# A change to a kernel

A Trainium2 kernel in raw Bass. Each change is traced through the code before it is run; then its result is given, and at the end why.

## The inputs

From the reference program:

~~~python
D_MODEL = 1024
BATCH = 1
SEQ = 512
DEPTH = 2
DEC_BATCH = 8
DEC_SEQ = 1
PAST_LEN = 4096
PAGE_SIZE = 128
ML_HEADS = 4
ML_DH = 128
ML_W = ML_HEADS * ML_DH
GLA_HEADS = 4
GLA_DK = 64
GLA_DV = 128
GLA_KW = GLA_HEADS * GLA_DK
GLA_VW = GLA_HEADS * GLA_DV
GLA_RANK = 16
GLA_TAU = 16.0
POOL_GROUPS = 4
POOL_GDIM = 128
POOL_W = POOL_GROUPS * POOL_GDIM
POOL_WINDOWS = (2, 4, 8, 16)
POOL_BUF = 15
N_BRANCH = 3
CHUNK = 64
D_FF = 2816
N_EXPERTS = 8
TOP_K = 2
D_FF_EXPERT = 1408
N_DENSE = (DEPTH + 1) // 2
N_MOE = DEPTH // 2
EPS = 1e-6
NEG = -1e30
IN_SPLITS = (ML_W, ML_W, ML_W, ML_HEADS, ML_HEADS, ML_W,
             GLA_KW, GLA_KW, GLA_VW, GLA_RANK, GLA_VW,
             POOL_W, N_BRANCH * D_MODEL)
D_IN = sum(IN_SPLITS)
kernel_name = 'hybrid_mlstm_gla_pool_decoder_step'
~~~

The reference program's inputs, by name, type and shape:

~~~text
x_prompt: float32 [1, 512, 1024]
x_sample: float32 [8, 1, 1024]
state_mlstm_C: float32 [2, 8, 4, 128, 128]
state_mlstm_n: float32 [2, 8, 4, 128]
state_mlstm_m: float32 [2, 8, 4]
state_gla_S: float32 [2, 8, 4, 64, 128]
state_pool_buf: float32 [2, 8, 15, 512]
norm1_g: float32 [2, 1024]
w_in: float32 [2, 1024, 7192]
mlstm_if_bias: float32 [2, 2, 4]
mlstm_norm_g: float32 [2, 512]
gla_gate_w: float32 [2, 16, 256]
gla_gate_b: float32 [2, 256]
gla_norm_g: float32 [2, 512]
pool_w: float32 [2, 4, 128, 128]
pool_scale: float32 [2, 512]
w_branch: float32 [2, 3, 512, 1024]
w_out: float32 [2, 1024, 1024]
norm2_g: float32 [2, 1024]
ffn_wg: float32 [1, 1024, 2816]
ffn_wu: float32 [1, 1024, 2816]
ffn_wd: float32 [1, 2816, 1024]
router_w: float32 [1, 1024, 8]
moe_wg: float32 [1, 8, 1024, 1408]
moe_wu: float32 [1, 8, 1024, 1408]
moe_wd: float32 [1, 8, 1408, 1024]
final_norm_g: float32 [1024]
~~~

## The kernel

This version passes the check below. Parts that the changes do not touch are left out, as marked.

~~~python
from contextlib import ExitStack
import numpy as np
import concourse.bass as bass
from concourse import mybir
F32 = mybir.dt.float32
F32R = mybir.dt.float32r
ALU = mybir.AluOpType
ACT = mybir.ActivationFunctionType
AX = mybir.AxisListType
P = 128
DEPTH = 2
D = 1024
KT = D // P
NP_TOK, NS_TOK = 512, 8
T = NP_TOK + NS_TOK
HALF = T // 2
TT = NP_TOK // P
H = 4
# ... lines 19 to 62 left out
C_ID, C_ONE, C_NEG, C_KEEP, C_SEL, C_INV, C_IOTA = 0, 128, 256, 384, 512, 1024, 1088
# ... lines 64 to 67 left out
class Steps:
    def __init__(self, sem, **phases):
        self.sem, self.end, n = sem, {}, 0
# ... lines 71 to 74 left out
    def after(self, name, rep=0):
        return rep * self.total + self.end[name]
# ... lines 77 to 80 left out
    before = sum(place(m) == place(n) for m in range(n + 1))
    a_turn = range(MOE0, MOE0 + S_JOB) if n >= MOE0 else range(FF_TURN)
    return 16 * before + j * (16 * sum(place(m) == place(n) for m in a_turn))
def turn(n):
# ... lines 85 to 91 left out
def token_tile(tt):
    return slice(tt * P, (tt + 1) * P)
def branch_out(k):
    return O_BRANCH + k - 2 * H
def decoder(nc, slabs, x_in, vectors, if_bias, gate_w, pool_w, consts, ml_m0, ml_n0, ml_C0,
# ... lines 97 to 99 left out
    def sb(name, shape, dt=F32, where=ctx):
        return where.enter_context(nc.sbuf_tensor(name, shape, dt))
    def sem(name):
        return ctx.enter_context(nc.semaphore(name))
    ps = ctx.enter_context(nc.psum_tensor("ps", [P, 8, 512], F32))
# ... lines 105 to 119 left out
    ident = con[:, C_ID:C_ID + P]
    ones = con[:, C_ONE:C_ONE + P]
    neg_mask = con[:, C_NEG:C_NEG + P]
    keep_mask = con[:, C_KEEP:C_KEEP + P]
    select = con[0:H, C_SEL:C_SEL + H * P].rearrange("k (r c) -> k r c", c=P)
# ... lines 125 to 129 left out
    head_half = con[:, C_HM:C_HM + 2]
    mix, early, late = ExitStack(), ExitStack(), ExitStack()
    br = sb("br", [P, 12, T], where=mix)
    gla_in = ExitStack()
    gq = sb("gq", [P, 2, T], where=gla_in)
    gk = sb("gk", [P, 2, T], where=gla_in)
    gv = sb("gv", [P, H, T], where=gla_in)
    gla_in.close()
    pa = sb("pa", [P, 2, NP_TOK], where=early)
    pd = sb("pd", [P, T], where=early)
    pw = sb("pw", [P, 4, P], where=early)
    ext = sb("ext", [P, 4, NS_TOK, 16], where=early)
    pred = sb("pred", [P, NS_TOK], where=early)
    sb("rest_of_gv", [P, (4 + H) * T - 2 * NP_TOK - T - 2 * 4 * P - NS_TOK], where=early)
    q = sb("q", [P, H, T], where=early)
    k = sb("k", [P, H, T], where=early)
    v = sb("v", [P, H, T], where=early)
    row_i = sb("row_i", [H, T], where=early)
    row_f = sb("row_f", [H, T], where=early)
# ... lines 149 to 154 stand in the diff
    m_s0 = sb("m_s0", [H, NS_TOK], where=early)
    m_new = sb("m_new", [H, NS_TOK], where=early)
    m_inter = sb("m_inter", [H, NS_TOK], where=early)
    ea = sb("ea", [P, 2, NS_TOK], where=early)
    gla_mem, gla_a, gla_b, gla_c = ExitStack(), ExitStack(), ExitStack(), ExitStack()
    qz = sb("qz", [P, H, T], where=gla_mem)
    la = sb("la", [P, 2, T], where=gla_a)
    gvt = sb("gvt", [P, TT, H * P], where=gla_a)
    gkt = sb("gkt", [P, TT, 256], where=gla_a)
    ge = sb("ge", [P, 3, 2, TT], where=gla_a)
    S = sb("S", [P, 2, P], where=gla_a)
    gla_i = ExitStack()
    glr = sb("glr", [16, T], where=gla_i)
    ggw = sb("ggw", [16, 256], where=gla_i)
    gla_i.close()
    dec = sb("dec", [P, 2, T], where=gla_b)
    gla_b.close()
    att = sb("att", [P, H, P], where=gla_c)
    S_in = sb("S_in", [P, 2, P], where=gla_c)
    Ut = sb("Ut", [P, 2, P], where=gla_c)
    gv8 = sb("gv8", [NS_TOK, H, P], where=gla_c)
    gla_c.close()
    gla_a.close()
    gd = ExitStack()
    Ss = sb("Ss", [P, 2, NS_TOK, P], where=gd)
    vb = sb("vb", [P, 2, NS_TOK, P], where=gd)
    gd.close()
# ... lines 182 to 192 stand in the diff
    n_row = sb("n_row", [1, H * P], where=ml_mem)
    ml_mem.close()
    samp = ExitStack()
    Cs = sb("Cs", [P, 2, NS_TOK, P], where=samp)
    kb = sb("kb", [P, 2, NS_TOK, P], where=samp)
    qb = sb("qb", [P, 2, NS_TOK, P], where=samp)
    sb("end_of_n_row", [P, NS_TOK], where=samp)
    n_s0 = sb("n_s0", [NS_TOK, H, P], where=samp)
    kq8 = sb("kq8", [NS_TOK, 2, H, P], where=samp)
    den8 = sb("den8", [NS_TOK, 3, H], where=samp)
    rec_b = sb("rec_b", [P, NS_TOK, H], where=samp)
    num8 = sb("num8", [P, NS_TOK], where=samp)
    vs8 = sb("vs8", [P, H, NS_TOK], where=samp)
    samp.close()
    early.close()
    br_hi = sb("br_hi", [P, 12, T], F32R, where=late)
    br_lo = sb("br_lo", [P, 12, T], F32R, where=late)
    mixed = sb("mixed", [P, KT, T], where=late)
# ... lines 211 to 269 left out
    arrived = [sem(f"arrived{i}") for i in range(RAW)]
    hi_ready, lo_ready = sem("hi_ready"), sem("lo_ready")
    slab_done = sem("slab_done")
    first_out_done = sem("first_out_done")
    emptied = [sem("emptied0"), sem("emptied1")]
    vectors_in = sem("vectors_in")
    squared, squares_used, ssq_ready = sem("squared"), sem("squares_used"), sem("ssq_ready")
    rs_steps, rs_col_steps = sem("rs_steps"), sem("rs_col_steps")
    mixed_hi_ready, mixed_lo_ready = sem("mixed_hi_ready"), sem("mixed_lo_ready")
    small_scaled, gate_scaled = sem("small_scaled"), sem("gate_scaled")
    gain_diag_ready, gain_row_ps, gain_row_ready = sem("gain_diag"), sem("gain_row_ps"), sem("gain_row")
    small_copied = sem("small_copied")
    act_scaled, gate_done = sem("act_scaled"), sem("gate_done")
    h_hi_ready, h_lo_ready = sem("h_hi_ready"), sem("h_lo_ready")
    ggw_in, m0_in, n0_in = sem("ggw_in"), sem("m0_in"), sem("n0_in")
    S_in_s, C_in, pool_loaded = [sem("S_in_s0"), sem("S_in_s1")], [sem("C_in0"), sem("C_in1")], sem("pool_loaded")
    st_S, st_C, st_nm, st_Cs, st_ns, st_Ss, st_pu, st_y, st_keep = (
        sem(n) for n in ("st_S", "st_C", "st_nm", "st_Cs", "st_ns", "st_Ss", "st_pu", "st_y", "st_keep"))
    g = Steps(sem("gla"), loga_pe=1, y=2, abs=2, exp=1, ln=1, loga=1, scan=8, diff=8, clip=1, e=5,
# ... lines 289 to 298 stand in the diff
    kq_rows_stored, den_stored, rec_in = sem("kq_rows_stored"), sem("den_stored"), sem("rec_in")
    kb_in, qb_in = [sem("kb_in0"), sem("kb_in1")], [sem("qb_in0"), sem("qb_in1")]
    pool_phases = {"ext": 1}
    for gi in range(4):
        pool_phases[f"w{gi}"] = 3 * (gi + 1) + 5
        pool_phases[f"mm{gi}"] = 1
        pool_phases[f"y{gi}"] = 1
    po = Steps(sem("pool"), **pool_phases)
    hn_n, hn_sq, hn_ssq = sem("head_normed"), sem("head_squared"), sem("head_ssq")
    hn_ln, hn_rs = sem("head_ln"), sem("head_rs")
    gated, br_hi_ready, br_lo_ready = sem("gated"), sem("br_hi_ready"), sem("br_lo_ready")
    gate_sig, mix_steps = sem("gate_sig"), sem("mix_steps")
    gate_stored = [sem("gate_stored0"), sem("gate_stored1")]
    gate_in = [sem(f"gate_in{i}") for i in range(GATE_PLACES)]
    sig_ready, act_hi, act_lo = sem("sig_ready"), sem("act_hi"), sem("act_lo")
    rt = Steps(sem("routing"), logits=1, turn=1, lt=2, cmp=2, tie=1, rank=1, sum=1, picks=3, mask=1,
               counted=1, pass1=1, pass2=1, pass3=1, ends=1, first=1, base=1, slot=1, prod=1, sumslot=1,
               index=1, past=1, expert=1, tables=3)
    wt = Steps(sem("shares"), norm=1, mx=1, sub=1, exp=1, tot=1, rtot=1, prob=1, mine=1, p2=1, two=1, rtwo=1,
# ... lines 318 to 342 left out
    def qkvu(i):
        return ((q, k, v)[i // H][:, i % H] if i < 3 * H else br[:, 8 + i - 3 * H])
    def gate_back(l, k):
        at = N_GATES * l + k
# ... lines 347 to 349 left out
        if S_BRANCH <= i < S_OUT:
            mp, s = divmod(i - S_BRANCH, 3)
            at = l * LAYER1 + S_BRANCH + 3 * mp
            if s > 0:
                two = slabs[at:at + 2, :, 4 * (s - 1):4 * s]
                return two.rearrange("n p k c -> p n k c")
            return slabs[at + 2]
        first_merge = Z_MO + 2 * H
        if first_merge <= i < S_BRANCH:
            mp, at = divmod(i - first_merge, 6)
            return slabs[l * LAYER1 + first_merge + 6 * mp + (4, 5, 0, 2, 1, 3)[at]]
        return slabs[n]
    def gate_kept(l, k):
        return gate_stored[k % 2], 16 * (N_GATES // 2 * l + k // 2 + 1)
    def split_whole(n, j=0):
        return lo_ready, rests(n, j)
    def out_ps(o):
        return ps[:, 2 * (o % 2):2 * (o % 2) + 2, 0:HALF]
    def gathered_ps(b):
# ... lines 369 to 374 stand in the diff
        return hg[:, :, CAP * lo + P:CAP * (lo + 1)].rearrange("p (b a) c -> p a b c", a=2)
    def tile_rows(i):
        return P if i < 4 else NS_TOK
    def pair(i):
        return 6 if i % 2 == 0 else 2
    def gain_of(r):
        return vec[:, r // 2, (V_N1, V_N2)[r % 2]:][:, 0:KT]
    def halves(ap):
        return ap.rearrange("p (a b) -> p a b", a=2)
    def mixers_done(l):
        return ((po.sem, po.after("y3", l)), (st_S, 16 * (l + 1)), (st_Ss, 32 * (l + 1)),
                (st_C, 16 * H * (l + 1)), (st_nm, 48 * (l + 1)), (st_Cs, 16 * H * (l + 1)),
                (st_ns, 16 * (l + 1)))
    @block.sync
    def _(sp):
        sp.dma_start(vec[:], vectors).then_inc(vectors_in, 16)
        def load(n):
            if n >= RAW:
                sp.wait_ge(*split_whole(slab_before(n)))
# ... lines 394 to 433 left out
    def _(pool):
# ... lines 435 to 439 left out
        def pool_average(l, gi):
            w, tt_op = WINDOWS[gi], nc.gpsimd.tensor_tensor
            src, shift = br[:, 8 + gi, 0:NP_TOK], 1
# ... lines 443 to 451 left out
            step(tt_op(pd[:, 0:NP_TOK], pd[:, 0:NP_TOK], br[:, 8 + gi, 0:NP_TOK], ALU.subtract))
# ... lines 453 to 458 left out
            step(tt_op(pd[:, NP_TOK:T], pred[:], br[:, 8 + gi, NP_TOK:T], ALU.subtract))
            steps[0] += 2
            pool.wait_ge(po.sem, po.after(f"y{gi}", l))
        for l in range(DEPTH):
# ... lines 463 to 472 left out
            pool.wait_ge(gc.sem, gc.after("ns", TT * l + TT - 1))
            for j in range(2):
                pool.dma_start(Ss[:, j], gla_S0[l, j]).then_inc(S_in_s[j], 16)
                for half in range(2):
                    own = v_rows[l, 2 * j + half].rearrange("b e -> (b e)").unsqueeze(0)
                    pool.dma_start(vb[64 * half:64 * half + 64, j].rearrange("p b e -> p (b e)"),
                                   own.to_broadcast([64, NS_TOK * P])).then_inc(vb_in[j], 16)
# ... lines 480 to 487 left out
            pool.wait_ge(rows.sem, rows.after("turned", l))
# ... lines 489 to 491 left out
            pool.dma_start(pool_u[l], br[:, 8:12, NP_TOK - POOL_BUF:T]).then_inc(st_pu, 16)
            pool.wait_ge(pool_loaded, 32 * (l + 1))
            steps[0] = po.total * l
            step(nc.gpsimd.tensor_copy(ext[:, :, :, POOL_BUF], br[:, 8:12, NP_TOK:T]))
            for h in range(H):
                pool_average(l, h)
                i = H * l + h
                pool.wait_ge(ml.sem, ml.after("cst", i))
# ... lines 500 to 503 left out
            pool.wait_ge(ml.sem, ml.after("h", H * l + H - 1))
# ... lines 505 to 507 left out
            def across(to, a, h, landed):
                own = kq_rows[l, a, h].rearrange("b e -> (b e)").unsqueeze(0)
                pool.dma_start(to[:, h % 2].rearrange("p b e -> p (b e)"),
                               own.to_broadcast([P, NS_TOK * P])).then_inc(landed[h % 2], 16)
# ... lines 512 to 518 left out
            pool.dma_start(rec_b[:].rearrange("p b h -> p (b h)"),
                           den_rows[l].to_broadcast([P, NS_TOK * H])).then_inc(rec_in, 16)
# ... lines 521 to 534 left out
            for k in range(N_GATES):
# ... lines 536 to 542 left out
                at, back = gate_back(l, k)
                pool.dma_start(gs[:, at], gates_kept[l, k]).then_inc(back[0], 16)
            if l == 0:
# ... lines 546 to 549 left out
                pool.dma_start(slots.rearrange("s d -> (s d)").rearrange("(p n c) -> p n c", p=P, c=ZEROS),
                               zeros[:].unsqueeze(1).to_broadcast([P, 25, ZEROS])).then_inc(
# ... lines 552 to 601 left out
    def _(act):
        def split_hi(n, j=0):
            act.wait_ge(arrived[place(n)], arrivals(n, j))
            if n >= SPL:
                act.wait_ge(slab_done, j * turn(n) + (n - SPL + 1))
            nc.scalar.activation(w_hi[:, n % SPL], raw[:, place(n)], ACT.Copy).then_inc(hi_ready, 1)
        def out_done(n):
            act.wait_ge(slab_done, n + 1)
        def gained_hi(r, kk, ready):
            act.wait_ge(*ready)
            nc.scalar.activation(h_hi[:, kk], x[:, kk], ACT.Copy,
                                 scale=gain_of(r)[:, kk:kk + 1]).then_inc(h_hi_ready, 1)
# ... lines 614 to 618 left out
        def norm(r):
            act.wait_ge(ssq_ready, r + 1)
            nc.scalar.activation(halves(rs[:, 0]), ps[:, 4:6, 0:HALF], ACT.Ln, bias=eps,
                                 scale=1.0 / D).then_inc(rs_steps, 1)
            act.wait_ge(rs_steps, 2 * r + 1)
            nc.scalar.activation(rs[:, 0], rs[:, 0], ACT.Exp, scale=-0.5).then_inc(rs_steps, 1)
        def inputs(l, nb, ob):
            for i in range(Z_Q):
# ... lines 627 to 629 left out
                if i == 0:
# ... lines 631 to 636 left out
                    nc.scalar.activation(row_f[:], row_f[:], ACT.Identity,
                                         bias=ifb[:, l, 1:2]).then_inc(rows.sem, 1)
        def gla(l):
# ... lines 640 to 645 left out
            nc.scalar.activation(dec[:], dec[:], ACT.Exp, scale=-1.0).then_inc(g.sem, 1)
            act.wait_ge(rows.sem, rows.after("abs", l))
            nc.scalar.activation(row_M[:], row_M[:], ACT.Exp, scale=-1.0).then_inc(rows.sem, 1)
# ... lines 649 to 657 left out
            nc.scalar.activation(ge[:, 0], mid, ACT.Exp, scale=1.0 / 16).then_inc(g.sem, 1)
            nc.scalar.activation(ge[:, 1], end, ACT.Exp, scale=1.0 / 16).then_inc(g.sem, 1)
            nc.scalar.activation(ea[:], la[:, :, NP_TOK:T], ACT.Exp, scale=1.0 / 16).then_inc(g.sem, 1)
            act.wait_ge(g.sem, g.after("clip", l) + 3)
            nc.scalar.activation(dec[:, :, 0:NP_TOK], la[:, :, 0:NP_TOK], ACT.Exp,
                                 scale=1.0 / 16).then_inc(g.sem, 1)
            act.wait_ge(g.sem, g.after("clip", l) + 4)
            nc.scalar.activation(la[:, :, 0:NP_TOK], la[:, :, 0:NP_TOK], ACT.Exp,
                                 scale=-1.0 / 16).then_inc(g.sem, 1)
            fill(2)
            for tt in range(TT):
                act.wait_ge(g.sem, g.after("turn", l))
                nc.scalar.activation(gvt[:, tt], ps[:, 4 + tt], ACT.Copy).then_inc(g.sem, 1)
            fill(1)
            act.wait_ge(g.sem, g.after("turnk", l))
            nc.scalar.activation(gv8[:], ps[0:NS_TOK, 4:8, 256:256 + P], ACT.Copy).then_inc(g.sem, 1)
            for tt in range(TT):
                act.wait_ge(g.sem, g.after("turnk", l))
                nc.scalar.activation(gkt[:, tt], ps[:, 4 + tt, 0:256], ACT.Copy).then_inc(g.sem, 1)
            fill(1)
            for tt in range(TT):
                rep = TT * l + tt
                fill(1)
                act.wait_ge(gc.sem, gc.after("o", rep))
                nc.scalar.activation(br[:, 4:8, token_tile(tt)],
                                     ps[:, 6, :].rearrange("p (h t) -> p h t", t=P),
                                     ACT.Copy).then_inc(gc.sem, 1)
                if tt == 2:
                    act.wait_ge(rows.sem, rows.after("m", l))
                    nc.scalar.activation(row_f[:, 0:NP_TOK], row_b[:, 0:NP_TOK], ACT.Exp,
                                         scale=-1.0).then_inc(rows.sem, 1)
# ... lines 689 to 691 left out
        def mlstm(l):
            act.wait_ge(rows.sem, rows.after("sdiff", l))
            nc.scalar.activation(w3[:], w3[:], ACT.Exp).then_inc(rows.sem, 1)
            fill(4)
            for h in range(H):
                rep = H * l + h
                at = lambda name: act.wait_ge(ml.sem, ml.after(name, rep))
                at("turn")
                nc.scalar.activation(kt[:], ps[:, 4].rearrange("p (a d) -> p a d", d=P),
                                     ACT.Copy).then_inc(ml.sem, 1)
                at("dm")
                for tt in range(TT):
                    nc.scalar.activation(wgt[:, tt, token_tile(tt)], dm[:, tt], ACT.Exp,
                                         bias=acol[:, tt, h:h + 1]).then_inc(ml.sem, 1)
                for tt in range(TT - 1):
                    rest = slice((tt + 1) * P, NP_TOK)
                    nc.scalar.activation(wgt[:, tt, rest], ps[:, 6, rest], ACT.Exp,
                                         bias=acol[:, tt, h:h + 1]).then_inc(ml.sem, 1)
                fill(4)
                at("out")
                nc.scalar.activation(C_t[:, h], ps[:, 5, 0:P], ACT.Copy).then_inc(ml.sem, 1)
# ... lines 713 to 719 stand in the diff
            fill(2)
            for h in range(H):
                fill(4)
        def pool_out(l, gi):
            act.wait_ge(po.sem, po.after(f"mm{gi}", l))
            act.wait_ge(st_pu, 16 * (l + 1))
            nc.scalar.activation(halves(br[:, 8 + gi]), ps[:, 4:6, 0:HALF], ACT.Copy,
                                 scale=vec[:, l, V_PS + gi:V_PS + gi + 1]).then_inc(po.sem, 1)
        def head_norm(l):
            act.wait_ge(ds.sem, ds.after("h", H * l + H - 1))
            for t in range(9):
                if t < 8:
                    i = 8 * l + t
                    if t >= 2:
                        act.wait_ge(hn_ssq, i - 1)
                    nc.scalar.activation(q[:, t % 2], br[:, t], ACT.Square).then_inc(hn_sq, 1)
                    if t % 2:
                        fill(1)
# ... lines 738 to 740 left out
                if t > 0:
                    b, i = (t - 1) % 2, 8 * l + t - 1
                    act.wait_ge(hn_ssq, i + 1)
                    nc.scalar.activation(halves(mixed[:, t - 1]), ps[:, 4 + 2 * b:6 + 2 * b, 0:HALF],
                                         ACT.Ln, bias=eps, scale=1.0 / P).then_inc(hn_ln, 1)
            act.wait_ge(hn_ln, 8 * (l + 1))
            for t in range(0, 8, 2):
                nc.scalar.activation(mixed[:, t:t + 2], mixed[:, t:t + 2], ACT.Exp,
                                     scale=-0.5).then_inc(hn_rs, 1)
# ... lines 750 to 760 left out
        def fill_out(l, i):
# ... lines 762 to 768 left out
            nc.scalar.activation(halves(sq[:, gate % 2]), out_ps(o), ACT.Copy).then_inc(emptied[o % 2], 1)
# ... lines 770 to 780 left out
        def gates(l):
            for k in range(AHEAD):
                gate_sigmoid(l, k)
            for j in range(2 * H):
# ... lines 785 to 790 left out
                nc.scalar.activation(br_hi[:, j], br[:, j], ACT.Copy).then_inc(br_hi_ready, 1)
                gate_sigmoid(l, j + AHEAD)
        def merge(l, nb, ob):
            def mixed_high(mp):
                act.wait_ge(mix_steps, 16 * l + 4 * (mp + 1))
                for kk in (2 * mp, 2 * mp + 1):
                    nc.scalar.activation(mixed_hi[:, kk], mixed[:, kk], ACT.Copy).then_inc(
# ... lines 798 to 807 left out
            for m in range(KT):
# ... lines 809 to 813 left out
                if l == 1 and m == 2:
                    act.wait_ge(gain_row_ps, 1)
                    nc.scalar.activation(gain_row[:].rearrange("p (a d) -> p a d", a=2), ps[:, 6:8],
                                         ACT.Copy).then_inc(gain_row_ready, 1)
        def hidden_tiles(nf, of, j, tiles):
            for t in range(tiles):
# ... lines 820 to 824 left out
                nc.scalar.activation(hidden(a_hi, j, t), af[:, t % 2], ACT.Copy).then_inc(act_hi, 1)
# ... lines 826 to 837 left out
        def gathered_hi(p, b):
            act.wait_ge(gathered, p * 2 + (2 - b))
            nc.scalar.activation(hg_part(b, 0), gathered_ps(b), ACT.Copy).then_inc(hg_hi_ready, 1)
            if b:
                nc.scalar.activation(hg_rest(0), gathered_rest(), ACT.Copy).then_inc(hg_hi_ready, 1)
        def turned(i, to, of, ready):
            rws = tile_rows(i)
            act.wait_ge(of, i + 1)
            nc.scalar.activation(to[0:rws, i].rearrange("p (a d) -> p a d", a=2),
                                 ps[0:rws, pair(i):pair(i) + 2], ACT.Copy).then_inc(ready, 1)
        def routing():
# ... lines 849 to 853 left out
            for rws, tiles in own_rows:
                nc.scalar.activation(rs_col[rws, tiles], ps[rws, 3, tiles], ACT.Ln,
                                     bias=eps[rws], scale=1.0 / D).then_inc(rs_col_steps, 1)
            act.wait_ge(rs_col_steps, 2)
            for rws, tiles in own_rows:
                nc.scalar.activation(rs_col[rws, tiles], rs_col[rws, tiles], ACT.Exp,
                                     scale=-0.5).then_inc(rs_col_steps, 1)
            for i in range(5):
                turned(i, xt, x_turned, x_rows_ready)
            act.wait_ge(wt.sem, wt.after("sub"))
            nc.scalar.activation(comb[:], comb[:], ACT.Exp).then_inc(wt.sem, 1)
        def expert_pass(j):
            s0, f0 = MOE0, j * FE_TILES
            last = FE_TILES - 1
            for f in range(FE_TILES):
# ... lines 869 to 884 left out
                nc.scalar.activation(ma_parts[:, f % 2, 0:CAP], ma[:, f % 2], ACT.Copy).then_inc(m_hi, 1)
# ... lines 886 to 895 left out
            nc.scalar.activation(yt[0:REST, 1].rearrange("p (a d) -> p a d", a=2), ps[0:REST, 6:8],
                                 ACT.Copy).then_inc(y_copied, 1)
        def last_norm():
            for i in range(6):
                if i < 5:
# ... lines 901 to 905 left out
                    nc.scalar.activation(rst[rws, i:i + 1], ssq[rws, i:i + 1], ACT.Sqrt, bias=eps[rws],
                                         scale=1.0 / D).then_inc(fin_root, 1)
                if i > 0:
                    rws = slice(0, tile_rows(i - 1))
                    act.wait_ge(fin_rs, i)
                    nc.scalar.activation(xt[rws, i - 1], xt[rws, i - 1], ACT.Copy,
                                         scale=rst[rws, i - 1:i]).then_inc(fin_scaled, 1)
# ... lines 913 to 943 left out
    def _(dve):
        tt_op = nc.vector.tensor_tensor
        ts_op = nc.vector.tensor_scalar
        stt_op = nc.vector.scalar_tensor_tensor
        def split_lo(n, j=0):
            dve.wait_ge(hi_ready, j * turn(n) + (n + 1))
# ... lines 950 to 965 left out
        def inputs(l, nb, ob):
            for i in range(Z_Q):
# ... lines 968 to 971 left out
                if i == Z_SMALL:
                    for first, buf in ((0, row_i), (32, row_f)):
# ... lines 974 to 979 left out
                    for n_rows, buf in ((H, row_i), (H, row_f), (16, glr)):
                        tt_op(buf[:], buf[:], rs[0:n_rows, 0], ALU.mult).then_inc(small_scaled, 1)
                for first, last, buf, at, scale in ((Z_GK, Z_GQ, gk, 0, None), (Z_GQ, Z_GV, gq, 0, DK ** -0.5),
                                                    (Z_GV, Z_Q, gv, 0, None)):
                    if first <= i < last:
                        to = halves(buf[:, at + i - first])
                        if scale is None:
                            ins = tt_op(to, out_ps(o), halves(rs[:, 0]), ALU.mult)
                        else:
                            ins = stt_op(to, out_ps(o), scale, halves(rs[:, 0]), ALU.mult, ALU.mult)
                        ins.then_inc(emptied[o % 2], 1)
        def gla(l):
# ... lines 992 to 1002 left out
            for j in range(2):
                for tt in range(TT):
                    inc(nc.vector.tensor_tensor_scan(dec[:, j, token_tile(tt)], la[:, j, token_tile(tt)],
                                                     la[:, j, token_tile(tt)], 0.0, ALU.add, ALU.bypass))
            at("scan")
            for j in range(2):
                for tt in range(TT):
                    c = tt * P + P // 2 - 1
                    inc(ts_op(la[:, j, token_tile(tt)], dec[:, j, token_tile(tt)], dec[:, j, c:c + 1],
# ... lines 1012 to 1026 left out
            for tt in range(TT):
                rep = TT * l + tt
                at = lambda name: dve.wait_ge(gc.sem, gc.after(name, rep))
                inc = lambda ins: ins.then_inc(gc.sem, 1)
                at("att")
                inc(tt_op(att[:], ps[:, 4].rearrange("p (h t) -> p h t", t=P),
                          keep_mask.unsqueeze(1).to_broadcast([P, H, P]), ALU.mult))
# ... lines 1034 to 1048 left out
        def gla_decode(l):
            for j in range(2):
                rep = 2 * l + j
                at = lambda name: dve.wait_ge(dg.sem, dg.after(name, rep))
                inc = lambda ins: ins.then_inc(dg.sem, 1)
                if j > 0:
                    dve.wait_ge(dg.sem, dg.after("oc", rep - 1))
# ... lines 1056 to 1059 left out
                at("scaled")
# ... lines 1061 to 1063 left out
                inc(nc.vector.tensor_copy(br[:, 4 + 2 * j:6 + 2 * j, NP_TOK:T],
                                          ps[:, 6, 0:16].rearrange("p (b h) -> p h b", h=2)))
        def by_token(state, factors):
            return tt_op(state, state, factors.unsqueeze(2).to_broadcast([P, NS_TOK, P]), ALU.mult)
# ... lines 1068 to 1072 left out
        def rows_gates(l):
            at, inc = rows_at(l), rows_inc
            at("gates")
            inc(stt_op(row_M[:], row_f[:], -1.0, row_f[:], ALU.mult, ALU.max))
            inc(ts_op(row_f[:], row_f[:], 0.0, None, ALU.min))
        def rows_sums(l):
            at, inc = rows_at(l), rows_inc
            at("ln")
            inc(tt_op(row_f[:], row_f[:], row_M[:], ALU.subtract))
            at("logf")
            inc(nc.vector.tensor_tensor_scan(row_b[:, pr], row_f[:, pr], row_f[:, pr], 0.0, ALU.add,
# ... lines 1084 to 1091 left out
            at("M")
            inc(tt_op(row_b[:, pr], row_b[:, pr], row_M[:, pr], ALU.add))
        def rows_negated(l):
            at, inc = rows_at(l), rows_inc
            at("M", 1)
            inc(ts_op(row_M[:, pr], row_M[:, pr], -1.0, None, ALU.mult))
        def rows_samples(l):
            at, inc = rows_at(l), rows_inc
            at("enm")
            dve.wait_ge(m0_in, 16 * (l + 1))
            inc(tt_op(m_inter[:], row_f[:, sa], m_s0[:], ALU.add))
            at("inter")
            inc(tt_op(m_new[:], m_inter[:], row_i[:, sa], ALU.max))
            at("smax")
            inc(tt_op(w3[:, 0], row_i[:, sa], m_new[:], ALU.subtract))
            inc(tt_op(w3[:, 1], m_inter[:], m_new[:], ALU.subtract))
            inc(ts_op(w3[:, 2], m_new[:], -1.0, None, ALU.mult))
        def mlstm_columns(l):
            at, inc = rows_at(l), rows_inc
# ... lines 1111 to 1116 stand in the diff
            at("turned")
        def mlstm(l):
            for h in range(H):
                rep = H * l + h
# ... lines 1121 to 1127 stand in the diff
                at("exps")
                inc(nc.vector.tensor_copy(wcol[:], wgt[:, :, NP_TOK - 1]))
                fill(2)
                at("sc01")
                for tt in range(2):
                    inc(tt_op(wgt[:, tt, tt * P:], wgt[:, tt, tt * P:], ps[:, 4 + tt, 0:NP_TOK - tt * P],
                              ALU.mult))
                fill(1)
                at("sc23")
                for tt in range(2, 4):
                    at_ps = ps[:, 4, 256 * (tt - 2):256 * (tt - 2) + NP_TOK - tt * P]
# ... lines 1139 to 1152 stand in the diff
            at = lambda name: dve.wait_ge(sn.sem, sn.after(name, l))
            inc = lambda ins: ins.then_inc(sn.sem, 1)
            keys, queries = kq8[:, 0], kq8[:, 1]
            over_heads = lambda w: w.unsqueeze(2).to_broadcast([NS_TOK, H, P])
            inc(tt_op(vs8[:], v[:, :, NP_TOK:T], w3b[:, :, 0:NS_TOK], ALU.mult))
            dve.wait_ge(kq_rows_stored, 16 * (l + 1))
            inc(tt_op(keys, keys, over_heads(w3t[:, 0]), ALU.mult))
            dve.wait_ge(n0_in, 16 * (l + 1))
            at("nt")
            inc(tt_op(n_s0[:], n_s0[:], over_heads(w3t[:, 1]), ALU.mult))
            at("n")
            inc(tt_op(n_s0[:], n_s0[:], keys, ALU.add))
            at("nsum")
            inc(tt_op(queries, queries, n_s0[:], ALU.mult))
            at("nq")
            inc(nc.vector.tensor_reduce(den8[:, 0], queries, AX.X, ALU.add))
            at("den")
            inc(stt_op(den8[:, 1], den8[:, 0], -1.0, den8[:, 0], ALU.mult, ALU.max))
            at("dabs")
            inc(tt_op(den8[:, 1], den8[:, 1], w3t[:, 2], ALU.max))
            at("dmax")
            inc(nc.vector.reciprocal(den8[:, 2], den8[:, 1]))
        def mlstm_decode(l):
# ... lines 1176 to 1179 left out
            for h in range(H):
                rep, b = H * l + h, h % 2
                C_h = Cs[:, b]
                at = lambda name: dve.wait_ge(ds.sem, ds.after(name, rep))
                inc = lambda ins: ins.then_inc(ds.sem, 1)
                if h > 0:
                    dve.wait_ge(ds.sem, ds.after("h", rep - 1))
                dve.wait_ge(C_in[b], 16 * (rep // 2 + 1))
                inc(by_token(C_h, w3b[:, h, NS_TOK:2 * NS_TOK]))
                dve.wait_ge(kb_in[b], 16 * (rep // 2 + 1))
                inc(by_token(kb[:, b], vs8[:, h]))
                fill(2)
                at("scaled")
                inc(tt_op(C_h, C_h, kb[:, b], ALU.add))
                at("add")
                dve.wait_ge(qb_in[b], 16 * (rep // 2 + 1))
# ... lines 1196 to 1202 left out
                inc(tt_op(br[:, h, NP_TOK:T], num8[:], rec_b[:, :, h], ALU.mult))
# ... lines 1204 to 1221 left out
        def gate_scale(l, k):
            if k >= N_GATES:
                return
            at, back = gate_back(l, k)
            dve.wait_ge(*back)
            tt_op(gs[:, at], gs[:, at], rs[:, 0], ALU.mult).then_inc(gate_scaled, 1)
        def gates(l):
# ... lines 1229 to 1233 left out
            for t in range(2 * H, 3 * H):
                nc.vector.tensor_copy(br_hi[:, t], br[:, t]).then_inc(br_hi_ready, 1)
# ... lines 1236 to 1238 left out
            for k in range(2 * H):
                dve.wait_ge(hn_rs, 4 * l + k // 2 + 1)
                gain = vec[:, l, V_ML + k:V_ML + k + 1]
                stt_op(br[:, k], br[:, k], gain, mixed[:, k], ALU.mult, ALU.mult).then_inc(hn_n, 1)
                at = gate_back(l, k)[0]
                dve.wait_ge(hn_n, 3 * H * l + k + max(0, k - H) + 1)
                if k >= H:
                    tt_op(br[:, k], br[:, k], gs[:, at], ALU.mult).then_inc(hn_n, 1)
                    dve.wait_ge(hn_n, 3 * H * l + 2 * k - H + 2)
                dve.wait_ge(gate_sig, N_GATES * l + k + 1)
                tt_op(br[:, k], br[:, k], mixed[:, k - H] if k >= H else gs[:, at], ALU.mult).then_inc(gated, 1)
# ... lines 1250 to 1262 left out
        def branch_lo(l, t):
            dve.wait_ge(br_hi_ready, 12 * l + (t + H) % (3 * H) + 1)
            tt_op(br_lo[:, t], br[:, t], br_hi[:, t].bitcast(F32), ALU.subtract).then_inc(br_lo_ready, 1)
# ... lines 1266 to 1289 left out
        def merge(l, nb, ob):
# ... lines 1291 to 1299 left out
            for m in range(KT):
# ... lines 1301 to 1307 left out
                if l == 1 and m == 0:
                    tt_op(rows_in[:].rearrange("p (a d) -> p a d", a=KT),
                          ident.unsqueeze(1).to_broadcast([P, KT, P]),
                          gain_of(3).unsqueeze(2).to_broadcast([P, KT, P]), ALU.mult).then_inc(
# ... lines 1312 to 1365 left out
        def routing():
# ... lines 1367 to 1373 left out
            at("turn")
# ... lines 1375 to 1378 left out
            other = lt[:].unsqueeze(2).to_broadcast([P, 5, E, E])
            own = lt[:].unsqueeze(3).to_broadcast([P, 5, E, E])
# ... lines 1381 to 1384 left out
            inc(tt_op(rk4[1], rk4[1], tie.unsqueeze(1).to_broadcast([P, 5, E, E]), ALU.mult))
# ... lines 1386 to 1413 left out
            inc(tt_op(slot[:], ps[:, 4, 64:64 + 5 * E].rearrange("p (t e) -> p t e", e=E),
                      slot_base[:].unsqueeze(1).to_broadcast([P, 5, E]), ALU.add))
            at("slot")
            inc(tt_op(picked[:], pick[:], slot[:].unsqueeze(1).to_broadcast([P, 2, 5, E]), ALU.mult))
# ... lines 1418 to 1423 left out
            inc(tt_op(past[:], iota[0:1, 0:NJ].unsqueeze(2).to_broadcast([1, NJ, E]),
                      ends[0:1].unsqueeze(1).to_broadcast([1, NJ, E]), ALU.is_ge))
# ... lines 1426 to 1437 left out
        def shares():
            at = lambda name: dve.wait_ge(wt.sem, wt.after(name))
            inc = lambda ins: ins.then_inc(wt.sem, 1)
            inc(tt_op(lt[:], lt[:], rs_col[:].unsqueeze(2).to_broadcast([P, 5, E]), ALU.mult))
# ... lines 1442 to 1444 left out
            wide = red[:].unsqueeze(2).to_broadcast([P, 5, E])
# ... lines 1446 to 1449 left out
            inc(nc.vector.reciprocal(red[:], red[:]))
# ... lines 1451 to 1453 left out
            inc(tt_op(picked[:], pick[:], comb[:].unsqueeze(1).to_broadcast([P, 2, 5, E]), ALU.mult))
# ... lines 1455 to 1459 left out
            inc(nc.vector.reciprocal(red[:], red[:]))
            at("rtwo")
            inc(tt_op(share[:], share[:], red[:].unsqueeze(1).to_broadcast([P, 2, 5]), ALU.mult))
# ... lines 1463 to 1470 left out
            inc(tt_op(is_low[:], is_low[:], share[:].unsqueeze(1).to_broadcast([P, 2, 2, 5]), ALU.mult))
# ... lines 1472 to 1524 left out
        def last_norm():
# ... lines 1526 to 1532 left out
            for i in range(7):
# ... lines 1534 to 1539 left out
                if 1 <= i < 6:
                    rws = slice(0, tile_rows(i - 1))
                    dve.wait_ge(fin_root, i)
                    nc.vector.reciprocal(rst[rws, i - 1:i], rst[rws, i - 1:i]).then_inc(fin_rs, 1)
                if i > 1:
# ... lines 1545 to 1547 left out
                    tt_op(x[:, :, P * (i - 2):P * (i - 2) + rws],
                          ps[:, b:b + 2].rearrange("p b (a c) -> p (b a) c", c=P)[:, :, 0:rws],
                          vec[:, 1, V_FN:V_FN + KT].unsqueeze(2).to_broadcast([P, KT, rws]),
# ... lines 1551 to 1587 left out
    def _(pe):
        mm = nc.tensor.matmul
        def exact(out, a, b, start=True, stop=True):
            return mm(out, a, b, start=start, stop=stop, skip_group_check=True)
# ... lines 1592 to 1612 left out
        def mean_squares(r):
            pe.wait_ge(squares_used, 8 * (r + 1))
            for hf in range(2):
                ins = exact(ps[:, 4 + hf, 0:HALF], ones, rs[:, 1, HALF * hf:HALF * (hf + 1)])
            ins.then_inc(ssq_ready, 1)
        def token_squares():
            pe.wait_ge(squares_used, 32)
            for i in range(5):
                rws = tile_rows(i)
                ins = exact(ps[0:rws, 3, i:i + 1], rs[:, 1, P * i:P * i + rws], ones[:, 0:1])
            ins.then_inc(ssq_ready, 1)
        def gla(l, ob):
            pe.wait_ge(ggw_in, 16 * (l + 1))
            pe.wait_ge(small_scaled, 3 * (l + 1))
            for j in range(2):
                for hf in range(2):
                    ins = exact(ps[:, 4 + 2 * j + hf, 0:HALF], ggw[:, j * P:(j + 1) * P],
# ... lines 1630 to 1635 left out
            for tt in range(TT):
                for h in range(H):
                    ins = nc.tensor.transpose(ps[:, 4 + tt, h * P:(h + 1) * P], gv[:, h, token_tile(tt)],
                                              ident)
# ... lines 1640 to 1642 left out
            for h in range(H):
                nc.tensor.transpose(ps[0:NS_TOK, 4 + h, 256:256 + P], gv[:, h, NP_TOK:T], ident)
            for tt in range(TT):
                for j in range(2):
                    ins = nc.tensor.transpose(ps[:, 4 + tt, j * P:(j + 1) * P], gk[:, j, token_tile(tt)],
                                              ident)
# ... lines 1649 to 1651 left out
            for tt in range(TT):
                rep = TT * l + tt
                if tt > 0:
                    pe.wait_ge(gc.sem, gc.after("ns", rep - 1))
                for h in range(H):
                    exact(ps[:, 4, h * P:(h + 1) * P], gk[:, h // 2, token_tile(tt)],
                          qz[:, h, token_tile(tt)])
                for j in range(2):
                    ins = exact(ps[:, 5, 256 * j:256 * (j + 1)], gkt[:, tt, j * P:(j + 1) * P],
# ... lines 1661 to 1663 left out
                pe.wait_ge(gc.sem, gc.after("sin", rep))
                for h in range(H):
                    out = ps[:, 6, h * P:(h + 1) * P]
                    exact(out, gvt[:, tt, h * P:(h + 1) * P], att[:, h], True, False)
                    ins = exact(out, S_in[:, h // 2], qz[:, h, token_tile(tt)], False, True)
                ins.then_inc(gc.sem, 1)
                fill(1)
        def gla_decode(l):
            for j in range(2):
                rep = 2 * l + j
                fill(4)
                if j > 0:
                    pe.wait_ge(dg.sem, dg.after("oc", rep - 1))
                pe.wait_ge(dg.sem, dg.after("add", rep))
                for b in range(NS_TOK):
                    ins = exact(ps[:, 6, 2 * b:2 * b + 2], Ss[:, j, b], qz[:, 2 * j:2 * j + 2, NP_TOK + b])
                ins.then_inc(dg.sem, 1)
        def mlstm(l):
            fill(4)
            pe.wait_ge(rows.sem, rows.after("sexp", l))
            pe.wait_ge(dg.sem, dg.after("oc", 2 * l + 1))
# ... lines 1685 to 1690 stand in the diff
            for h in range(H):
                exact(ps[:, 5, 24 * h:24 * h + 24], select[:, h], w3[:].rearrange("h a b -> h (a b)"))
            for i in range(2):
                pe.wait_ge(*evac(l * O_LAYER1 + Z_PU - 1 - i))
            for a, rows_of in enumerate((k, q)):
                for h in range(H):
                    ins = nc.tensor.transpose(ps[0:NS_TOK, 6 + a, h * P:(h + 1) * P],
                                              rows_of[:, h, NP_TOK:T], ident)
            ins.then_inc(rows.sem, 1)
            pe.wait_ge(rows.sem, rows.after("turned", l))
            pe.wait_ge(st_Ss, 32 * (l + 1))
            for h in range(H):
                rep = H * l + h
# ... lines 1704 to 1709 stand in the diff
                exact(ps[:, 6], select[:, h], row_M[:, 0:NP_TOK]).then_inc(ml.sem, 1)
                fill(2)
                at("scol")
                for tt in range(2):
                    ins = exact(ps[:, 4 + tt, 0:NP_TOK - tt * P], k[:, h, token_tile(tt)],
                                q[:, h, tt * P:NP_TOK])
                ins.then_inc(ml.sem, 1)
                fill(1)
                at("p01")
                for tt in range(2, 4):
                    c = 256 * (tt - 2)
                    ins = exact(ps[:, 4, c:c + NP_TOK - tt * P], k[:, h, token_tile(tt)],
                                q[:, h, tt * P:NP_TOK])
                ins.then_inc(ml.sem, 1)
# ... lines 1724 to 1740 stand in the diff
                ins.then_inc(po.sem, 1)
                fill(1)
        def mlstm_decode(l):
            fill(2 + 4 * H)
        def head_norm(l):
            pe.wait_ge(po.sem, po.after("y3", l))
            for t in range(8):
                i = 8 * l + t
                pe.wait_ge(hn_sq, i + 1)
                if t >= 2:
                    pe.wait_ge(hn_ln, i - 1)
                for hf in range(2):
                    ins = exact(ps[:, 4 + 2 * (t % 2) + hf, 0:HALF], ones,
                                q[:, t % 2, HALF * hf:HALF * (hf + 1)])
                ins.then_inc(hn_ssq, 1)
                if t % 2:
                    fill(1)
        def fill(k):
# ... lines 1759 to 1771 left out
        def merge(l, nb, ob):
# ... lines 1773 to 1784 left out
            for m in range(KT):
                slab_to_out(nb + S_OUT + m, ob + O_OUT + m, mixed_hi, mixed_lo,
                            None if m else (mixed_lo_ready, l))
                if l == 1 and m == 1:
                    pe.wait_ge(gain_diag_ready, 1)
                    for hf in range(2):
                        ins = exact(ps[:, 6 + hf], ones, rows_in[:, 512 * hf:512 * (hf + 1)])
# ... lines 1792 to 1813 left out
        def gather(p, b):
            if b:
                pe.wait_ge(rows_loaded, p * 80 + 80)
                for c in range(2):
                    nc.tensor.transpose(ps[:, 2 + c, P:2 * P], rest_in[:, c * P:(c + 1) * P], ident)
            for m in range(4 * b, 4 * b + 4):
                ins = nc.tensor.transpose(ps[:, m // 2, 256 * (m % 2):256 * (m % 2) + P],
                                          rows_in[:, m * P:(m + 1) * P], ident)
            ins.then_inc(gathered, 1)
        def turn_tile(i, of, turned):
            rws = tile_rows(i)
            for kk in range(KT):
                ins = nc.tensor.transpose(ps[0:rws, pair(i) + kk // 4, P * (kk % 4):P * (kk % 4 + 1)],
                                          of[:, kk, P * i:P * i + rws], ident)
            ins.then_inc(turned, 1)
        def routing():
# ... lines 1830 to 1833 left out
            for i in range(5):
                rws = P if i < 4 else NS_TOK
                ins = nc.tensor.transpose(ps[0:rws, 4, E * i:E * (i + 1)], lrow[:, P * i:P * i + rws],
                                          ident[0:E, 0:E])
            ins.then_inc(rt.sem, 1)
            for i in range(5):
# ... lines 1840 to 1844 left out
                if i == 1:
                    at("mask")
                    sel = sel_t[:].rearrange("p t e -> p (t e)")
                    exact(ps[:, 4, 64:64 + 5 * E], keep_mask, sel, True, False)
                    for back in range(1, 5):
                        exact(ps[:, 4, 64 + E * back:64 + 5 * E], ones, sel[:, 0:E * (5 - back)], False, back == 4)
                    for t in range(5):
                        ins = exact(ps[:, 5, 0:E], ones, sel[:, E * t:E * (t + 1)], t == 0, t == 4)
# ... lines 1853 to 1928 left out
        for i in range(5):
# ... lines 1930 to 1933 left out
            for kk in range(KT):
                ins = nc.tensor.transpose(ps[:, pair(i) + kk // 4, P * (kk % 4):P * (kk % 4) + rws],
                                          xt[0:rws, i, P * kk:P * (kk + 1)], ident[0:rws, 0:rws])
# ... lines 1937 to 2053 left out
~~~

## The check

Each version is built for the chip and then run in the instruction-level simulator with its race detector on. The run must end, and the outputs must be finite and agree with the reference within bounds. A version can fail by a data race, a semaphore race, a deadlock, NaN or inf, wrong values, a read of memory that it has not written, or a refusal by the build. The simulator fills memory that was never written with NaN and refuses most reads of bytes that still belong to an earlier tile.

## Change 1, to the kernel above

~~~diff
--- before.py
+++ after.py
@@ -149,6 +149,7 @@
     row_b = sb("row_b", [H, T], where=early)
     row_M = sb("row_M", [H, T], where=early)
     acol = sb("acol", [P, TT, H], where=early)
+    fcol = sb("fcol", [P, TT, H], where=early)
     w3 = sb("w3", [H, 3, NS_TOK], where=early)
     w3b = sb("w3b", [P, H, 3 * NS_TOK], where=early)
     w3t = sb("w3t", [NS_TOK, 3, H], where=early)
@@ -182,11 +183,12 @@
     gla_mem.close()
     ml_mem = ExitStack()
     kt = sb("kt", [P, TT, P], where=ml_mem)
-    vt = sb("vt", [P, TT, P], where=ml_mem)
+    vt = sb("vt", [P, TT, P + 1], where=ml_mem)
     wgt = sb("wgt", [P, TT, NP_TOK], where=ml_mem)
     dm = sb("dm", [P, TT, P], where=ml_mem)
-    den = sb("den", [P, NP_TOK], where=ml_mem)
-    den2 = sb("den2", [P, NP_TOK], where=ml_mem)
+    out_rows = sb("out_rows", [P, TT, P], where=ml_mem)
+    den = sb("den", [P, TT], where=ml_mem)
+    sb("beside_den", [P, NP_TOK - TT], where=ml_mem)
     vw = sb("vw", [P, TT, P], where=ml_mem)
     wcol = sb("wcol", [P, TT], where=ml_mem)
     C_t = sb("C_t", [P, H, P], where=ml_mem)
@@ -289,10 +291,12 @@
               qk=11, turn=TT, copy=TT, turnk=TT, copyk=TT + 1)
     gc = Steps(sem("gla_chunk"), att=1, mask=1, sin=2, o=1, ocopy=1, su=4, ns=2)
     dg = Steps(sem("gla_decode"), scaled=2, add=1, o=1, oc=1)
+    ones_beside = sem("ones_beside")
     rows = Steps(sem("rows"), gates=2, abs=2, exp=1, ln=1, logf=1, b=1, a=1, M=1, m=2, enm=1,
-                 inter=1, smax=1, sdiff=3, sexp=1, turn=1, turned=4)
+                 inter=1, smax=1, sdiff=3, sexp=1, turn=1, turned=5)
     ml = Steps(sem("mlstm"), turn=1, copies=2, dm=1, exps=7, scol=1, sc01=1, p01=2, sc23=1, p23=2,
-               vw=1, out=1, cst=2, absd=1, maxd=1, rec=1, h=1)
+               vw=1, out=1, cst=2, absd=1, maxd=1, rec=1,
+               scaled=TT, back=1, h=1)
     sn = Steps(sem("sample_norm"), vs=1, nt=1, n=1, nsum=1, nq=1, den=1, dabs=1, dmax=1, drec=1)
     ds = Steps(sem("mlstm_decode"), scaled=2, add=1, cq=1, num=1, h=1)
     v_rows_stored, vb_in = sem("v_rows_stored"), [sem("vb_in0"), sem("vb_in1")]
@@ -369,6 +373,8 @@
         return ps[:, 2 * b:2 * b + 2].rearrange("p b (a c) -> p b a c", a=2)[:, :, :, 0:P]
     def hg_part(b, lo):
         return hg[:, 4 * b:4 * b + 4, CAP * lo:CAP * lo + P].rearrange("p (b a) c -> p b a c", a=2)
+    def out_sums():
+        return ps[:, 6:8, 0:2 * (P + 1)].rearrange("p a (b c) -> p a b c", c=P + 1)[:, :, :, P]
     def gathered_rest():
         return ps[:, 2:4, P:2 * P].rearrange("p a (b c) -> p a b c", c=REST)
     def hg_rest(lo):
@@ -713,7 +719,12 @@
                 nc.scalar.activation(n_row[:, h * P:(h + 1) * P], ps[0:1, 5, P:2 * P],
                                      ACT.Copy).then_inc(ml.sem, 1)
                 at("cst")
-                nc.scalar.activation(den[:], ps[:, 7], ACT.Abs).then_inc(ml.sem, 1)
+                nc.scalar.activation(den[:].rearrange("p (a b) -> p a b", b=2), out_sums(), ACT.Abs).then_inc(ml.sem, 1)
+                at("rec")
+                for tt in range(TT):
+                    c = (P + 1) * (tt % 2)
+                    nc.scalar.activation(out_rows[:, tt], ps[:, 6 + tt // 2, c:c + P], ACT.Copy,
+                                         scale=den[:, tt:tt + 1]).then_inc(ml.sem, 1)
                 fill(2)
                 pool_out(l, h)
                 fill(1)
@@ -1111,6 +1122,8 @@
             fill(4)
             at("turn")
             inc(nc.vector.tensor_copy(acol[:], ps[:, 4, 0:16].rearrange("p (a h) -> p a h", h=H)))
+            inc(nc.vector.tensor_copy(fcol[:], ps[:, 4, 64:80].rearrange("p (a h) -> p a h", h=H)))
+            nc.vector.memset(vt[:, :, P:P + 1], 1.0).then_inc(ones_beside, 1)
             inc(nc.vector.tensor_copy(w3t[:], ps[0:NS_TOK, 4, 32:44].rearrange("p (a h) -> p a h", h=H)))
             inc(nc.vector.tensor_copy(w3b[:], ps[:, 5, 0:96].rearrange("p (h w) -> p h w", h=H)))
             inc(nc.vector.tensor_copy(kq8[:].rearrange("b a h e -> b a (h e)"), ps[0:NS_TOK, 6:8]))
@@ -1121,7 +1134,7 @@
                 at = lambda name: dve.wait_ge(ml.sem, ml.after(name, rep))
                 inc = lambda ins: ins.then_inc(ml.sem, 1)
                 at("turn")
-                inc(nc.vector.tensor_copy(vt[:], ps[:, 5].rearrange("p (a d) -> p a d", d=P)))
+                inc(nc.vector.tensor_copy(vt[:, :, 0:P], ps[:, 5].rearrange("p (a d) -> p a d", d=P)))
                 at("copies")
                 inc(tt_op(dm[:], ps[:, 6].rearrange("p (a d) -> p a d", d=P),
                           neg_mask.unsqueeze(1).to_broadcast([P, TT, P]), ALU.add))
@@ -1139,14 +1152,14 @@
                     inc(tt_op(wgt[:, tt, tt * P:], wgt[:, tt, tt * P:], at_ps, ALU.mult))
                 at("scol")
                 dve.wait_ge(ml.sem, ml.after("p23", rep))
-                inc(tt_op(vw[:], vt[:], wcol[:].unsqueeze(2).to_broadcast([P, TT, P]), ALU.mult))
+                inc(tt_op(vw[:], vt[:, :, 0:P], wcol[:].unsqueeze(2).to_broadcast([P, TT, P]), ALU.mult))
                 fill(1)
                 at("absd")
-                inc(tt_op(den[:], den[:], ps[:, 4], ALU.max))
+                inc(tt_op(den[:], den[:], fcol[:, :, h], ALU.max))
                 at("maxd")
-                inc(nc.vector.reciprocal(den2[:], den[:]))
-                at("rec")
-                inc(tt_op(br[:, h, 0:NP_TOK], ps[:, 6], den2[:], ALU.mult))
+                inc(nc.vector.reciprocal(den[:], den[:]))
+                at("back")
+                inc(nc.vector.tensor_copy(br[:, h, 0:NP_TOK], ps[:, 6]))
                 fill(3)
                 at("h")
         def sample_norms(l):
@@ -1685,6 +1698,8 @@
             for tt in range(TT):
                 nc.tensor.transpose(ps[:, 4, H * tt:H * tt + H], row_i[:, token_tile(tt)],
                                     ident[0:H, 0:H])
+                nc.tensor.transpose(ps[:, 4, 64 + H * tt:64 + H * tt + H], row_f[:, token_tile(tt)],
+                                    ident[0:H, 0:H])
             for a in range(3):
                 nc.tensor.transpose(ps[0:NS_TOK, 4, 32 + H * a:32 + H * a + H], w3[:, a],
                                     ident[0:H, 0:H])
@@ -1704,6 +1719,9 @@
                 at = lambda name: pe.wait_ge(ml.sem, ml.after(name, rep))
                 if h > 0:
                     pe.wait_ge(po.sem, po.after(f"y{h - 1}", l))
+                    pe.wait_ge(ml.sem, ml.after("h", rep - 1))
+                else:
+                    pe.wait_ge(ones_beside, l + 1)
                 for tt in range(TT):
                     nc.tensor.transpose(ps[:, 4, tt * P:(tt + 1) * P], k[:, h, token_tile(tt)], ident)
                     nc.tensor.transpose(ps[:, 5, tt * P:(tt + 1) * P], v[:, h, token_tile(tt)], ident)
@@ -1724,17 +1742,20 @@
                 fill(1)
                 at("vw")
                 for tt in range(TT):
-                    exact(ps[:, 6, tt * P:], vt[:, tt], wgt[:, tt, tt * P:], tt == 0, tt == TT - 1)
-                for tt in range(TT):
-                    exact(ps[:, 7, tt * P:], ones, wgt[:, tt, tt * P:], tt == 0, tt == TT - 1)
-                exact(ps[:, 4], select[:, h], row_f[:, 0:NP_TOK])
+                    c = (P + 1) * (tt % 2)
+                    for ts in range(tt + 1):
+                        exact(ps[:, 6 + tt // 2, c:c + P + 1], wgt[:, ts, token_tile(tt)], vt[:, ts],
+                              ts == 0, ts == tt)
                 for tt in range(TT):
                     exact(ps[:, 5, 0:P], vw[:, tt], kt[:, tt], tt == 0, tt == TT - 1)
                 for tt in range(TT):
                     ins = exact(ps[0:1, 5, P:2 * P], wcol[:, tt:tt + 1], kt[:, tt], tt == 0, tt == TT - 1)
                 ins.then_inc(ml.sem, 1)
                 fill(2)
-                pe.wait_ge(ml.sem, ml.after("h", rep))
+                at("scaled")
+                for tt in range(TT):
+                    ins = nc.tensor.transpose(ps[:, 6, tt * P:(tt + 1) * P], out_rows[:, tt], ident)
+                ins.then_inc(ml.sem, 1)
                 pe.wait_ge(po.sem, po.after(f"w{h}", l))
                 for hf in range(2):
                     ins = exact(ps[:, 4 + hf, 0:HALF], pw[:, h], pd[:, HALF * hf:HALF * (hf + 1)])
~~~

### Trace

1. The diff, hunk by hunk.
- `fcol` [P, 4, 4] joins `early`.
- `vt` widens to 129 columns, `out_rows` and a 4-column `den` with `beside_den` replace the two wide buffers.
- `ones_beside` is new; `rows.turned` goes 4 to 5; `ml` gains `scaled=4, back=1`.
- `out_sums()` views column 128 of each 129-wide block of banks 6 and 7.
- ACT takes Abs of four sums per token, waits `rec`, then writes four scaled `out_rows`.
- DVE copies `fcol` from bank 4 columns 64:80 and memsets the ones column of `vt`.
- DVE fills only `vt[:, :, 0:P]`; `vw` reads those columns; max and reciprocal work on [P, 4]; after `back` it copies bank 6 to `br`.
- PE adds four transposes of `row_f`, waits for `h` or `ones_beside`, forms outputs with tokens on partitions, waits `scaled`, and transposes back into bank 6.

2. Does `turned=5` match? The increments are acol, fcol, w3t, w3b and kq8, five on `rows.sem`. The memset increments `ones_beside` instead. The count closes.

3. Does `ml` match? After `cst=2` come Abs (1), max (1), reciprocal (1), four ACT copies (`scaled`), one PE increment after the last transpose (`back`) and one DVE copy (`h`). Each stage waits for the preceding one: `at("cst")`, `at("absd")`, `at("maxd")`, `at("rec")`, `at("scaled")`, `at("back")`. No two increments of adjoining phases are concurrent. This closes.

4. Setup transposes. `row_i` goes to columns 0:16 of bank 4, `w3` to 32:44, `row_f` to 64:80. For tt=3 the last range is 76:80, and the DVE view `(a h)` gives token tile a, head h. `row_f` got exp(-m) on ACT with an increment for `enm`, and PE waits for the later `sexp`. The data is ready and disjoint.

5. Who writes the ones before the first read? `nc.vector.memset(vt[:, :, P:P + 1], 1.0)` does, once a layer. `kt` and `vt` lie inside the old `qz`, whose size is 2080 floats against 512 + 516. Are reads of `qz` over? PE waits for `dg.after("oc", 2 * l + 1)` before the transposes that raise `turn`, and DVE waits for `turn`. In layer 0 PE waits `ones_beside` >= 1, in layer 1 >= 2. Head copies touch only columns 0:128, so heads 1 to 3 still find ones. This closes.

6. Output matmuls. For tt=0, ts=0 writes bank 6, columns 0:129. For tt=1, ts=0 and 1 write columns 129:258. For tt=3, ts=0..3 write bank 7, columns 129:258. The stationary operand is `wgt[:, ts, token_tile(tt)]`, [source, token], and the moving operand is `vt[:, ts]`, [source, 129], so the result is [token, value plus sum]. Only ts <= tt is read, which is the written triangle. A start in the second group clears bits, not data (the Trainium skill, PSUM), and the first group is already finished. It closes.

7. Abs and scaling. `out_sums()` has shape [P, 2, 2]: bank a, block b, token tile 2a+b. `den` is viewed likewise. `fcol[:, :, h]` is [P, 4]. Each ACT copy has `scale=den[:, tt:tt + 1]`, a legal per-partition fp32 operand. The wait for `rec` covers the read of the reciprocal. The maths is value / max(|sum|, exp(-m)), as before.

8. Bank reuse. PE overwrites bank 6 with transposes after `scaled`, when all four ACT reads have completed. DVE reads bank 6 after `back`. Meanwhile pool matmuls write banks 4 and 5. Is their former protection, the removed wait for `h`, still needed? Bank 4's last reader is the `p23` multiplication and bank 5's are the two `cst` copies; `scaled` follows both. ACT's `pool_out` reads 4:6 while DVE reads 6: different banks. The next head writes bank 6 only after `h` of rep-1. For head 3, `head_norm` on PE follows `hn_sq`, which follows `ds` `h` on a DVE that had waited for its own `h`. This closes.

9. SBUF reuse between heads. `out_rows` is rewritten after the next `rec`, itself behind PE's wait for the previous `h`, hence behind `back`. `den` is rewritten by Abs after `cst` of the next head. `vt` is rewritten after the next `turn`, long after `out`. Closed.

10. Could the new wait for `back` stop the fills? Per head PE runs fills 2, 1, 1, 2, then 1. DVE runs 2, 1, 1, then 3 after `back`. PE reaches `scaled` having needed six units, while DVE has passed four. Before the change DVE's `fill(3)` did not depend on PE passing its `fill(2)`. If DVE's splits did not lead PE by enough, PE would wait for `lo_ready` and DVE for `back`. The body of `fill` and its lead are left out, as is the value of `SPL`. The printed `slab_done` wait of `n - SPL + 1` shows a ring built for splitting ahead, but not the lead. The point stays open, and no cycle is shown.

11. Do the overlays still hold? Before: 512+512+2048+512+512+512+512+4+512+512 = 6148 floats of `ml_mem`, against 3·2048 + 8 = 6152 before `n_s0`. After: 512+516+2048+512+512+4+508+512+4+512+512 = 6152. By nominal sizes `n_row` ends exactly where `n_s0` starts. If each buffer were rounded to 32 bytes, `vt` would take 520, `den` 8, `beside_den` 512 and `wcol` 8, for 6168, and 16 floats of `n_row` would lie over `n_s0` on partition 0. The old total would then be exactly 6152, which makes that rounding plausible. The Trainium skill does not say how the allocator rounds, and the line that loads `n_s0` is left out. An unordered load there would be a data race. This too stays a risk rather than a shown fault.

12. `fcol` adds 64 bytes a partition and the `ml_mem` growth is of the same order; the space total cannot be formed. Operands are legal: GpSimd touches no PSUM in the new lines, outputs are fp32, and the matmul widths are 129 at most.

13. Weighing: every new value, semaphore count and bank handover closes. The riskiest new access is the shared bank 6, closed by `at("scaled")` and `at("back")`. What remains is the exact-fit overlay of `n_row` and `n_s0` under rounding (a data race if real) and the split lead in step 10 (a deadlock if real). Neither is established by the printed lines, so a pass is the forecast, with a substantial reserve.

Verdict before the run: it passes the check (chance of passing: 60 in 100).

### Result

The version read memory that it had not written, or went out of bounds.

~~~text
RuntimeError: Attempt to read data for sbuf tensor n_s0 (id: 73) accessed memory that's potentially conflicting with
  - n_row (line 101, 
~~~

## Trying a fix

Step 11 of the trace found it. The message's `n_s0` (id 73) and `n_row` are that step's pair: with 32-byte rounding `n_row` ends at 6168, 16 floats past the 6152 where `n_s0` starts. The unused `beside_den` can give those floats back.

~~~diff
--- before.py
+++ after.py
@@ -189,5 +189,5 @@
     out_rows = sb("out_rows", [P, TT, P], where=ml_mem)
     den = sb("den", [P, TT], where=ml_mem)
-    sb("beside_den", [P, NP_TOK - TT], where=ml_mem)
+    sb("beside_den", [P, NP_TOK - 16], where=ml_mem)
     vw = sb("vw", [P, TT, P], where=ml_mem)
     wcol = sb("wcol", [P, TT], where=ml_mem)
~~~

`beside_den` falls from 508 floats, rounded to 512, to 496, so `vw`, `wcol`, `C_t` and `n_row` regain their offsets from before the change and `n_row` ends at 6152. Nothing reads the padding, no count changes, and the space total does not grow. The rounding is inferred but matches both layouts. The remaining risks are a later fault, wrong values or the fill order of step 10, which the first failure may have hidden. Chance of passing: 82 in 100.

The patched version passed the check.

The run bears out the repair: moving the end of `n_row` back by 16 floats was enough, and no later fault showed; the patched version was not run on a chip. The rounding itself is still inferred from the layouts. The patch cures the overlap, adds no order and gives up only unused padding. Widening `end_of_n_row` by 16 floats is another place to mend.

## Why change 1 failed

The deciding rule is that the simulator refuses most reads of bytes which another tensor still claims; it comes from the check's text and the message. Before the change only the match between the rounded sizes of `ml_mem` and the filler `end_of_n_row` kept the two buffers apart.

The shared bytes are real addresses, but whether a chip would compute wrongly depends on the left-out order of the `n_s0` load against `n_row`'s writes and store.

The trace in hindsight. Step 11 reached the place and the arithmetic, then ranked the overlap as "a risk rather than a shown fault", and step 13 forecast a pass.

The printed code offered more weight than was given. `end_of_n_row` is sized to 8 floats, while declared shapes need only 4. The name says that it marks the end of `n_row`, and rounding `wcol` from 4 to 8 makes the two ends meet.

Step 11 also expected a data race, and only if the load were unordered. Here the check refused a read of bytes that belong to another tensor, so the class was the bad read.

Step 1's "four sums per token" is wrong: each token has one sum per head, and each partition holds the sums of four tokens.

Step 10's possible deadlock over the fills did not occur: the patched version keeps those lines and ended.

To carry over. When a change resizes buffers in an arena overlaid by another with a hand-sized filler, sum both layouts with each buffer rounded, taking the rounding from how the old layout meets its filler. An exact fit by declared sizes need not be a fit once the small or odd-sized buffers round up.
